# A change to a kernel

A Trainium2 kernel in raw Bass. Each change is traced through the code before it is run; then its result is given, and at the end why.

## The inputs

From the reference program:

~~~python
D_MODEL = 1024
BATCH = 1
SEQ = 256
DEPTH = 2
HEAD_DIM = 64
N_HEADS_A = 4
N_HEADS_B = 4
N_HEADS_C = 4
N_HEADS_D = 4
WA = N_HEADS_A * HEAD_DIM
WB = N_HEADS_B * HEAD_DIM
WC = N_HEADS_C * HEAD_DIM
WD = N_HEADS_D * HEAD_DIM
MIX_WIDTH = WA + WB + WC + WD
DIFF_HALF = HEAD_DIM // 2
Q_BLOCK = 128
MOBA_BLOCK = 256
MOBA_TOPK = 3
DSA_Q_RANK = 128
DSA_KV_RANK = 128
IDX_HEADS = 4
IDX_DIM = 64
DSA_TOPK_MAX = 256
T5_BUCKETS = 32
T5_MAX_DIST = 128
N_BIAS_HEADS = N_HEADS_A + N_HEADS_B + N_HEADS_D
D_FF = 2816
CONV_WIDTH = 3
EPS = 1e-6
NEG = -1e30
SPLIT_SIZES = (WA, WA, WA,
               WB, WB, WB,
               WC, WC, WC, N_HEADS_C, WC,
               DSA_Q_RANK, DSA_KV_RANK, IDX_DIM, IDX_HEADS)
IN_COLS = sum(SPLIT_SIZES)
kernel_name = "hybrid_parallel_heads_diff_moba_fox_dsa_convffn"
_drawn_inputs = setup_inputs
def setup_inputs(seed: int = 0) -> dict:
    key = jax.random.key(seed)
    ks = jax.random.split(key, 20)
    f32 = jnp.float32
    def nrm(k, shape, scale):
        return jax.random.normal(k, shape, f32) * scale
    return {
        "x": nrm(ks[0], (BATCH, SEQ, D_MODEL), 1.0),
        "c": nrm(ks[1], (BATCH, D_MODEL), 1.0),
        "w_ada": nrm(ks[2], (DEPTH, D_MODEL, 6 * D_MODEL), D_MODEL ** -0.5),
        "b_ada": nrm(ks[3], (DEPTH, 6 * D_MODEL), 0.02),
        "norm1_gain": 1.0 + nrm(ks[4], (DEPTH, D_MODEL), 0.02),
        "w_in": nrm(ks[5], (DEPTH, D_MODEL, IN_COLS), D_MODEL ** -0.5),
        "f_bias": 2.0 + nrm(ks[6], (DEPTH, N_HEADS_C), 0.5),
        "diff_lambda": nrm(ks[7], (DEPTH, 4, DIFF_HALF), 0.1),
        "diff_subln_gain": 1.0 + nrm(ks[8], (DEPTH, HEAD_DIM), 0.02),
        "w_dq_up": nrm(ks[9], (DEPTH, DSA_Q_RANK, WD), DSA_Q_RANK ** -0.5),
        "w_didx_q": nrm(ks[10], (DEPTH, DSA_Q_RANK, IDX_HEADS * IDX_DIM), DSA_Q_RANK ** -0.5),
        "w_dkv_up": nrm(ks[11], (DEPTH, DSA_KV_RANK, 2 * WD), DSA_KV_RANK ** -0.5),
        "w_out": nrm(ks[12], (DEPTH, MIX_WIDTH, D_MODEL), MIX_WIDTH ** -0.5),
        "t5_table": nrm(ks[13], (T5_BUCKETS, N_BIAS_HEADS), 0.5),
        "norm2_gain": 1.0 + nrm(ks[14], (DEPTH, D_MODEL), 0.02),
        "w_ffn_up": nrm(ks[15], (DEPTH, D_MODEL, 2 * D_FF), D_MODEL ** -0.5),
        "ffn_conv_w": nrm(ks[16], (DEPTH, CONV_WIDTH, 2 * D_FF), CONV_WIDTH ** -0.5),
        "ffn_conv_b": nrm(ks[17], (DEPTH, 2 * D_FF), 0.02),
        "w_ffn_down": nrm(ks[18], (DEPTH, D_FF, D_MODEL), D_FF ** -0.5),
        "final_gain": 1.0 + nrm(ks[19], (D_MODEL,), 0.02),
    }
def setup_inputs(seed=0):
    import zlib
    import numpy as np
    out = dict(_drawn_inputs(seed))
    spreads = {}
    factors = {'norm1_gain': 4.199,
     'diff_lambda': 3.941,
     'diff_subln_gain': 7.942,
     'norm2_gain': 2.919,
     'ffn_conv_b': 3.515,
     'final_gain': 2.887}
    for name, (base, spread) in spreads.items():
        noise = np.random.default_rng([zlib.crc32(name.encode()), seed]).standard_normal(out[name].shape)
        drawn = base * np.exp(spread * noise) if base else spread * noise
        out[name] = __import__('jax').numpy.asarray(drawn.astype(out[name].dtype))
    for name, factor in factors.items():
        out[name] = (out[name] * factor).astype(out[name].dtype)
    return out
~~~

## The kernel

This version passes the check below. Parts that the changes do not touch are left out, as marked.

~~~python
import math
from contextlib import ExitStack
import concourse.bass as bass
import numpy as np
from concourse import mybir
F32 = mybir.dt.float32
F32R = mybir.dt.float32r
ACT = mybir.ActivationFunctionType
ALU = mybir.AluOpType
AX = mybir.AxisListType
P = 128
EPS = 1e-6
BIG = 1e30
TAKEN = -3e38
D_MODEL, SEQ, DEPTH, D_FF = 1024, 256, 2, 2816
HEAD, HALF, HEADS = 64, 32, 4
GROUP = HEADS * HEAD
KT = D_MODEL // P
TT = SEQ // P
UC = 256
FT = D_FF // P
STEPS = FT // 2
BUCKETS, T5_MAX = 32, 128
TOPK = min(256, SEQ // 4)
C_FC = 9 * GROUP
IN_COLS = C_FC + HEADS + GROUP + 2 * P + HEAD + HEADS
TAIL = IN_COLS - C_FC
T_GC, T_LAT = HEADS, HEADS + GROUP
T_KIDX = T_LAT + 2 * P
T_WIDX = T_KIDX + HEAD
IN_UNITS = [("tail", 256, 256), ("tail", 512, TAIL - 512), ("tail", 0, 256)]
IN_UNITS += [(what, g, UC) for g in range(3) for what in "qkv"]
NI = len(IN_UNITS)
NO = D_MODEL // UC
PER_LAYER = NI + NO + 3 * STEPS
RAW = 3
MAPS = [(0, h, c) for h in range(4) for c in range(2)] + [(g, h, 0) for g in (1, 2, 3) for h in range(4)]
NM = len(MAPS)
SCALE = [HALF ** -0.5, HEAD ** -0.5, HEAD ** -0.5, HEAD ** -0.5]
# ... lines 40 to 42 left out
VROWS = [64 + 2 * FT, 4 * FT, 2 * FT + 2 * KT]
def bucket_rows():
    y = np.arange(384)
    dist = SEQ - 1 - y
    exact = BUCKETS // 2
    d = np.maximum(dist, 0)
    ratio = np.maximum(d, 1).astype(np.float32) / np.float32(exact)
    large = exact + (np.log(ratio) / np.float32(math.log(T5_MAX / exact)) * np.float32(BUCKETS - exact)).astype(np.int32)
    bucket = np.where(d < exact, d, np.minimum(large, BUCKETS - 1))
    rows = np.zeros((BUCKETS + 1, 384), np.float32)
    rows[bucket, y] = dist >= 0
    rows[BUCKETS] = dist < 0
    return rows
def direct_units():
    ada = [[("ada", l, u) for u in range(6 * D_MODEL // UC)] for l in range(DEPTH)]
    return ada[0][:8] + [("dsa", 0, 0)] + ada[0][8:] + ada[1] + [("dsa", 1, 0)]
def layer_schedule(l):
    s = []
    def unit(i, then=True):
        s.append(("unit", i, 0, KT))
        s.append(("evac", i))
        s.append(("split", i + RAW))
    def ada(la, u):
        return [("ada", la, u), ("ada_turn", la, u)]
    def maps(a, b):
        for m in range(a, b):
            if m < NM:
                s.append(("scores", m))
            if 0 <= m - 1 < NM:
                s.append(("softmax", m - 1))
            if 0 <= m - 2 < NM:
                s.append(("probs", m - 2))
            if 0 <= m - 4 < NM:
                s.append(("values", m - 4))
                if (m - 4) % 4 == 3:
                    s.append(("heads", (m - 4) // 4))
                if m - 4 == 7:
                    s.append(("subln", 0))
                if m - 4 == 9:
                    s.append(("subln_end", 0))
    late = [("ada", 0, u) for u in range(8, 24, 2)] if l == 0 else []
    fill = iter([("ada", 1, u) for u in range(0, 8, 2)] if l == 0 else [])
    def some(n):
        for _, e in zip(range(n), fill):
            s.extend([e, ("ada_turn",) + e[1:]])
    unit(0)
    unit(1)
    s.append(("latents", 0))
    unit(2)
    s.append(("latents_up", 0))
    unit(3)
    s.append(("forget", 0))
    s.append(("index", 0))
    unit(4)
    s.append(("forget_up", 0))
    s.append(("choose", 0))
    unit(5)
    s.append(("choose", 1))
    at = 0
    for i in range(6, NI):
        e = late.pop(0) if late else None
        if e:
            s.append(e)
        unit(i)
        if e:
            s.append(("ada_turn",) + e[1:])
        if i < 8:
            s.append(("choose", i - 4))
        if i >= 7:
            maps(at, at + 2)
            at += 2
    for e in late:
        s.append(e)
        maps(at, at + 1)
        at += 1
        s.append(("ada_turn",) + e[1:])
    maps(at, 14)
    s.append(("turn", 0))
    some(1)
    maps(14, 17)
    s.append(("turn", 1))
    some(1)
    maps(17, 18)
    s.append(("unit", NI, 0, 4))
    maps(18, 20)
    s.append(("unit", NI + 1, 0, 4))
    maps(20, 22)
    s.append(("turn", 2))
    some(1)
    maps(22, 23)
    s.append(("unit", NI, 4, 6))
    maps(23, 24)
    s.append(("unit", NI + 1, 4, 6))
    s.append(("turn", 3))
    some(1)
    for i in range(NI, NI + NO):
        s.append(("unit", i, 6 if i < NI + 2 else 0, KT))
        s.append(("resid", i - NI))
        if i > NI:
            s.append(("mean", i - NI - 1))
# ... lines 143 to 146 left out
def trunk(nc, x, c, w_ada, b_ada, norm1_gain, w_in, f_bias, diff_lambda, diff_subln_gain, w_dq_up,
          w_didx_q, w_dkv_up, w_out, t5_table, norm2_gain, w_ffn_up, ffn_conv_w, ffn_conv_b,
          w_ffn_down, final_gain, buckets, out):
    DIRECT = direct_units()
    DSLOTS = 3
# ... lines 152 to 154 left out
    with ExitStack() as ctx:
        def sb(name, shape, dt=F32):
            return ctx.enter_context(nc.sbuf_tensor(name, shape, dt))
        def sem(name):
            return ctx.enter_context(nc.semaphore(name))
        bank = [ctx.enter_context(nc.psum_tensor(f"bank{i}", [P, 512], F32)) for i in range(8)]
# ... lines 161 to 202 left out
        top8 = sb("top8", [P, 8])
# ... lines 204 to 206 left out
        score = sb("score", [P, 3, P])
        toeplitz = nc.dram_tensor("toeplitz", (3 * HEADS, 384), F32, kind="Internal").ap()
# ... lines 209 to 221 left out
        gate_c = tail[:, :, T_GC:T_GC + GROUP]
        flipped = qkT[:, :, :, :, :].rearrange("p g w h t -> p (g w h t)")[:, 0:3 * HEADS * SEQ].rearrange(
            "p (h k) -> p h k", k=SEQ)
        FLIP_BANKS = [1, 2, 3, 4, 5, 6]
# ... lines 226 to 251 left out
        mod_ready = sem("mod_ready")
# ... lines 253 to 255 left out
        x_new = sem("x_new")
# ... lines 257 to 268 left out
        up_read = sem("up_read")
# ... lines 270 to 276 left out
        lfw_ready = sem("lfw_ready")
# ... lines 278 to 281 left out
        low_ready = sem("low_ready")
# ... lines 283 to 289 left out
        idx_acc = sem("idx_acc")
        lat_inv = sem("lat_inv")
        ki_ready = sem("ki_ready")
        up_ready = sem("up_ready")
        gate_exp = sem("gate_exp")
# ... lines 295 to 308 left out
        dve_own = sem("dve_own")
        def unit_no(l, i):
            return PER_LAYER * l + i
        def wait_raw(eng, n):
            eng.wait_ge(raw_in[n % RAW], 16 * (n // RAW + 1))
        def ada_no(l, u):
            return 12 * l + u // 2
        def mlp_ada(l, j):
            return (l + 1, 8 + 2 * (j - 1)) if l + 1 < DEPTH and 1 <= j <= 8 else None
        def unit_width(i):
            return IN_UNITS[i][2] if i < NI else UC
        def unit_shape(i):
            return KT * unit_width(i)
        SC = HEADS + NM
        turn_order = []
        for st, i in [e[:2] for e in schedules[0]]:
# ... lines 325 to 328 left out
        NT = len(turn_order)
# ... lines 330 to 340 left out
        def wait_turned(eng, l, n, slack=0):
            kind, k = freed_by[n]
            if kind == "act":
                eng.wait_ge(pt_act, act_frees * l + k)
            elif kind == "dve":
                eng.wait_ge(pt_dve, dve_frees * l + k)
            else:
                eng.wait_ge(turn_lo, 4 * l + k + 1)
# ... lines 349 to 352 left out
                def rows(t, first, src, n):
                    sp.dma_start(rows_in[first:first + n, l, t, :], src.rearrange("(r n) -> r n", n=P)).then_inc(
                        rows_sem, 16)
# ... lines 356 to 392 left out
            def load_mlp(l, o, what, j):
                n = unit_no(l, NI + NO + o)
                sp.wait_ge(lo_done, n - RAW + 1)
                dst = raw[n % RAW]
                if what == "down":
                    src = w_ffn_down[l, j * UC:(j + 1) * UC, :].rearrange("(f p) n -> p f n", p=P)
                    dst = dst[:, :].rearrange("p (f n) -> p f n", f=2)
                else:
                    c0 = j * UC + (D_FF if what == "value" else 0)
                    src = w_ffn_up[l].rearrange("(k p) n -> p k n", p=P)[:, :, c0:c0 + UC]
                    dst = dst[:, :].rearrange("p (k n) -> p k n", k=KT)
                sp.dma_start(dst, src).then_inc(raw_in[n % RAW], 16)
# ... lines 405 to 448 left out
        def _(pool):
# ... lines 450 to 461 left out
                                    base=1 - P, pattern=[[1, P]], channel_multiplier=1).then_inc(consts, 1)
            for l in range(DEPTH):
                for e in schedules[l]:
                    if e[0] == "latents":
                        pool.wait_ge(lat_inv, l + 1)
                        nc.gpsimd.tensor_tensor(lat_ss[:, :], lat_ss[:, :], half[:, 0:4], ALU.pow).then_inc(lat_root, 1)
                    elif e[0] == "subln":
# ... lines 469 to 474 left out
                    elif e[0] == "choose" and e[1] == 0:
                        pool.wait_ge(idx_acc, 2 * HEADS * (l + 1))
                        nc.gpsimd.affine_select(out=score[:, 0::2, :], in_=score[:, 0::2, :], compare_op=ALU.is_ge,
                                                fill=-BIG, base=0, pattern=[[0, 2], [-1, P]],
# ... lines 479 to 498 left out
        def _(pe):
            def product3(dst, lhs, rhs, first, last, check=False):
                (lh, ll), (rh, rl) = lhs, rhs
                pe.matmul(dst, lh, rh, start=first, stop=False, skip_group_check=check)
                pe.matmul(dst, lh, rl, start=False, stop=False, skip_group_check=check)
                return pe.matmul(dst, ll, rh, start=False, stop=last, skip_group_check=check)
            def ada(l, u):
                n = ada_no(l, u)
                if n:
                    pe.wait_ge(mod_ready, n)
                for half in range(2):
                    a = direct_at[("ada", l, u + half)]
                    pe.wait_ge(direct_in[a % DSLOTS], direct_value(a))
                    w = direct[a % DSLOTS][:, :].rearrange("p (k n) -> p k n", k=KT)
                    for i in range(2):
                        for g in range(4):
                            k = 4 * i + g
                            mm = pe.matmul(bank[7][32 * g:32 * g + 32, half * UC:(half + 1) * UC], cond[:, k, :],
                                           w[:, k, :], start=(i == 0), stop=(i == 1))
                    mm.then_inc(direct_used, 1)
            def ada_turn(l, u):
                n = ada_no(l, u)
                pe.wait_ge(ada_rows, n + 1)
                for ct in range(4):
                    mm = pe.transpose(bank[7][:, ct * P:(ct + 1) * P], ada_row[:, ct * P:(ct + 1) * P], ident[:, :])
                mm.then_inc(ada_turned, 1)
            def direct_value(a):
                return 16 * sum(3 if DIRECT[b][0] == "dsa" else 1 for b in range(a % DSLOTS, a + 1, DSLOTS))
            def mean_of(n, p):
                pe.wait_ge(squares, 4 * n + p + 1)
                for k in (2 * p, 2 * p + 1):
                    mm = pe.matmul(bank[7][:, SEQ:2 * SEQ], mean_w[:, :], wide[:, k, :],
                                   start=(k == 0), stop=(k == KT - 1), skip_group_check=True)
                if p == KT // 2 - 1:
                    mm.then_inc(ms_ready, 1)
                    pe.wait_ge(ms_inv, n + 1)
            def mean_square(n):
                for p in range(KT // 2):
                    mean_of(n, p)
            def unit_product(l, i, bk, wait_act=None, k0=0, k1=KT):
                n = unit_no(l, i)
                pe.wait_ge(lo_done, n + 1)
                width = unit_width(i) if i < NI else UC
                wh = w_hi[n % RAW][:, 0:KT * width].rearrange("p (k n) -> p k n", k=KT)
                wl = w_lo[n % RAW][:, 0:KT * width].rearrange("p (k n) -> p k n", k=KT)
                token_rows = i < NI and IN_UNITS[i][0] in ("tail", "v")
                for t in range(2):
                    for k in range(k0, k1):
                        if wait_act is not None and t == 0:
                            pe.wait_ge(act_lo_ready, wait_act + k + 1)
                        s = slice(t * P, (t + 1) * P)
                        if token_rows:
                            mm = product3(bk[:, t * width:(t + 1) * width],
                                          (act_hi[:, k, s], act_lo[:, k, s]), (wh[:, k, :], wl[:, k, :]),
                                          k == 0 and t == 0, k == KT - 1, True)
                        else:
                            mm = product3(bk[:, t * SEQ:(t + 1) * SEQ], (wh[:, k, s], wl[:, k, s]),
                                          (act_hi[:, k, :], act_lo[:, k, :]), k == 0 and t == 0, k == KT - 1, True)
                return mm
# ... lines 558 to 585 left out
            def scores(l, m):
                s = SC * l + HEADS + m
                g, h, comp = MAPS[m]
                if m < 2:
                    pe.wait_ge(idx_relu, HEADS * l + HEADS - 1 + m)
                else:
                    pe.wait_ge(low_ready, 2 * (NM * l + m - 2) + 2)
                p0, width = ((h % 2) * HEAD + comp * HALF, HALF) if g == 0 else ((h % 2) * HEAD, HEAD)
                q = qkT[p0:p0 + width, g, 0, h // 2, :]
                k = qkT[p0:p0 + width, g, 1, h // 2, :]
                pe.matmul(bank[2 + s % 2][:, 0:P], q[:, 0:P], k[:, 0:P], start=True, stop=True)
                pe.matmul(bank[2 + s % 2][:, P:3 * P], q[:, P:2 * P], k, start=True, stop=True).then_inc(s_ready, 1)
            for l in range(DEPTH):
# ... lines 599 to 601 left out
                for e in schedules[l]:
                    st, i = e[0], e[1]
                    if st == "unit":
                        if l == 0 and i == 1:
                            pe.wait_ge(flip_read, 1)
                        if 2 <= i < NI + 2:
                            pe.wait_ge(in_read, NI * l + i - 1)
                        elif i >= NI + 2:
                            pe.wait_ge(x_new, 4 * (2 * l + 1) + i - NI - 1)
                        if i >= NI:
                            pe.wait_ge(turn_lo, 4 * l + e[3] // 2)
                        mm = unit_product(l, i, bank[i % 2], KT * norm if i == 0 else None, e[2], e[3])
                        if e[3] == KT:
                            mm.then_inc(unit_used, 1)
                    elif st == "mean":
# ... lines 617 to 645 left out
                        mm.then_inc(direct_used, 1)
                    elif st == "index":
                        pe.wait_ge(up_read, 4 * l + 4)
                        for h in range(HEADS):
                            s = SC * l + h
                            if h >= 2:
                                pe.wait_ge(idx_relu, HEADS * l + h - 1)
# ... lines 653 to 655 left out
                            pe.matmul(b[:, P:3 * P], qiT[r, h // 2, P:2 * P], kiT[r, :], start=True,
                                      stop=True).then_inc(s_ready, 1)
                    elif st == "forget_up":
                        pe.wait_ge(lf_ready, l + 1)
                        lf = fz[:, 3, :].rearrange("p (t h) -> p t h", t=TT)
                        pe.matmul(bank[7][:, 128:132], upto[:, 0:P], lf[:, 0, :], start=True, stop=True)
                        pe.matmul(bank[7][:, 132:136], upto[:, P:2 * P], lf[:, 0, :], start=True, stop=False)
                        pe.matmul(bank[7][:, 132:136], upto[:, 0:P], lf[:, 1, :], start=False,
                                  stop=True).then_inc(cum_ready, 1)
                        pe.wait_ge(lfw_ready, l + 1)
                        for h in range(HEADS):
                            b = bank[4 + h // 2][:, (h % 2) * SEQ:(h % 2 + 1) * SEQ]
                            pe.matmul(b, lf_wide[:, h, :], upto[:, :], start=True, stop=False)
# ... lines 669 to 706 left out
                def up(j, which):
                    o = 0 if j == 0 and which == 0 else 1 if j == 0 else 3 * j - 1 + which
                    if j > 0:
                        pe.wait_ge(conv_read, 2 * (STEPS * l + j - 1) + which + 1)
                    mm = unit_product(l, NI + NO + o, bank[which], KT * (norm + 1) if j == 0 and which == 0 else None)
                    mm.then_inc(unit_used, 1)
                    if which == 0 and mlp_ada(l, j):
                        ada(*mlp_ada(l, j))
# ... lines 715 to 746 left out
        def _(act):
            def split_hi(n, width=UC):
                wait_raw(act, n)
                if n >= RAW:
                    act.wait_ge(unit_used, n - RAW + 1)
                nc.scalar.activation(w_hi[n % RAW][:, 0:KT * width], raw[n % RAW][:, 0:KT * width],
                                     ACT.Copy).then_inc(hi_done, 1)
            def squares_of(n):
                for p in range(KT // 2):
                    act.wait_ge(x_new, 4 * n + p + 1)
                    nc.scalar.activation(wide[:, 2 * p:2 * p + 2, :], xT[:, 2 * p:2 * p + 2, :], ACT.Square).then_inc(
                        squares, 1)
            def take_rows(l, u):
                act.wait_ge(direct_used, direct_at[("ada", l, u + 1)] + 1)
                nc.scalar.activation(ada_row[:, :], bank[7][:, :], ACT.Copy).then_inc(ada_rows, 1)
            def root(n):
                act.wait_ge(ms_inv, n + 1)
                nc.scalar.activation(rstd[:, :], rstd[:, :], ACT.Sqrt).then_inc(rstd_ready, 1)
            def modulated(n, l, shift):
                for k in range(KT):
                    act.wait_ge(scaled, KT * n + k + 1)
                    nc.scalar.activation(act_hi[:, k, :], wide[:, k, :], ACT.Identity,
                                         bias=mod[:, l, shift + k:shift + k + 1]).then_inc(act_hi_ready, 1)
# ... lines 770 to 793 left out
            for l in range(DEPTH):
                if l > 0:
                    squares_of(2 * l)
                    root(2 * l)
                    for i in range(RAW):
                        split_hi(unit_no(l, i), unit_width(i))
                modulated(2 * l, l, 0)
                if l == 0:
                    for i, b in enumerate(FLIP_BANKS):
                        act.wait_ge(flip_ready, i + 1)
                        nc.scalar.activation(bias[:, 2 * i:2 * i + 2, :],
                                             bank[b][:, :].rearrange("p (h k) -> p h k", h=2), ACT.Copy).then_inc(
                            flip_read, 1)
                for e in schedules[l]:
# ... lines 808 to 812 left out
                    elif st == "evac":
                        kind, g, width = IN_UNITS[i]
                        act.wait_ge(unit_used, unit_no(l, i) + 1)
                        src = bank[i % 2][:, 0:2 * width].rearrange("p (t n) -> p t n", t=2)
                        if kind == "tail":
# ... lines 818 to 820 left out
                        else:
                            nc.scalar.activation(qkT[:, g, "qk".index(kind), :, :], src, ACT.Copy,
                                                 scale=-SCALE[g] if kind == "q" else 1.0).then_inc(in_read, 1)
                    elif st == "latents":
                        act.wait_ge(in_read, NI * l + 2)
                        nc.scalar.activation(ki_twice, tail[:, :, T_KIDX:T_KIDX + HEAD].unsqueeze(2).to_broadcast(
                            [P, TT, 2, HEAD]), ACT.Copy).then_inc(ki_ready, 1)
                        act.wait_ge(latT_ready, l + 1)
                        nc.scalar.activation(latT[:, :, :], bank[6][:, :].rearrange("p (w t) -> p w t", w=2),
                                             ACT.Copy).then_inc(latT_read, 1)
                        nc.scalar.activation(kiT[:, :], bank[4][:, 0:SEQ], ACT.Copy).then_inc(latT_read, 1)
                    elif st == "latents_up":
                        two = lambda b: bank[b][:, :].rearrange("p (t n) -> p t n", t=2)
                        act.wait_ge(up_ready, 3 * l + 1)
                        nc.scalar.activation(qkT[:, 3, 0, :, :], two(2), ACT.Copy, scale=-SCALE[3]).then_inc(up_read, 1)
                        act.wait_ge(up_ready, 3 * l + 2)
                        nc.scalar.activation(qiT[:, :, :], two(3), ACT.Copy,
                                             scale=HEAD ** -0.5 * HEADS ** -0.5).then_inc(up_read, 1)
                        act.wait_ge(up_ready, 3 * l + 3)
                        nc.scalar.activation(qkT[:, 3, 1, :, :], two(4), ACT.Copy).then_inc(up_read, 1)
                        act.wait_ge(direct_used, direct_at[("dsa", l, 0)] + 1)
                        nc.scalar.activation(v_sb[:, 3, :, :], two(5), ACT.Copy).then_inc(up_read, 1)
                    elif st == "forget":
                        act.wait_ge(fz_ready, 2 * l + 2)
                        nc.scalar.activation(fz[:, 1, :], fz[:, 1, :], ACT.Exp, scale=-1.0).then_inc(fe_ready, 1)
                        nc.scalar.activation(gate_c, gate_c, ACT.Exp,
                                             scale=-1.0).then_inc(gate_exp, 1)
                        act.wait_ge(fe_ready, 2 * l + 1)
                        nc.scalar.activation(fz[:, 1, :], fz[:, 1, :], ACT.Ln, bias=one[:, :]).then_inc(fe_ready, 1)
                    elif st == "index":
                        for h in range(HEADS):
                            act.wait_ge(s_ready, SC * l + h + 1)
                            if h >= 2:
                                act.wait_ge(idx_acc, 2 * (HEADS * l + h - 1))
                            nc.scalar.activation(relu[h % 2], bank[2 + h % 2][:, 0:384].rearrange("p (b k) -> p b k", b=3),
                                                 ACT.Relu).then_inc(idx_relu, 1)
                    elif st == "forget_up":
                        act.wait_ge(cum_ready, 2 * l + 1)
                        nc.scalar.activation(ncq[:, :], bank[7][:, 128:128 + TT * HEADS], ACT.Copy,
                                             scale=-1.0).then_inc(ncq_ready, 1)
                        act.wait_ge(ncq_ready, l + 1)
                        act.wait_ge(cum_ready, 2 * l + 2)
# ... lines 863 to 898 left out
                def last_tap(j, which):
                    o = which if j == 0 else 3 * j - 1 + which
                    act.wait_ge(unit_used, first + o + 1)
                    if j > 0:
                        act.wait_ge(prod_done, STEPS * l + j)
                    for f in range(2):
                        ch = which * FT + 2 * j + f
                        nc.scalar.activation(conv[:, which, f, :], bank[which][:, f * SEQ:(f + 1) * SEQ], ACT.Identity,
                                             scale=vec[:, l, V_W2 + ch:V_W2 + ch + 1],
                                             bias=vec[:, l, V_CB + ch:V_CB + ch + 1]).then_inc(tap_ready, 1)
# ... lines 909 to 921 left out
                    if j > 0:
                        act.wait_ge(unit_used, first + 3 * j + 2)
                    nc.scalar.activation(mlp_hi[:, :, :], prod, ACT.Copy).then_inc(mlp_hi_ready, 1)
            squares_of(2 * DEPTH)
            root(2 * DEPTH)
            for t in range(TT):
                for q in range(2):
# ... lines 929 to 932 left out
        def _(dve):
            count = [0]
            def own(ins):
                count[0] += 1
                ins.then_inc(dve_own, 1)
                dve.wait_ge(dve_own, count[0])
            def split_lo(n, width=UC):
                dve.wait_ge(hi_done, n + 1)
                s = slice(0, KT * width)
                nc.vector.tensor_tensor(w_lo[n % RAW][:, s], raw[n % RAW][:, s], w_hi[n % RAW][:, s].bitcast(F32),
                                        ALU.subtract).then_inc(lo_done, 1)
            def inverse(n):
                dve.wait_ge(ms_ready, n + 1)
                own(nc.vector.tensor_scalar(rstd[:, :], bank[7][:, SEQ:2 * SEQ], EPS, None, ALU.add))
                nc.vector.reciprocal(rstd[:, :], rstd[:, :]).then_inc(ms_inv, 1)
            def modulated(n, l, which):
                dve.wait_ge(rstd_ready, n + 1)
                shift = 3 * KT * which
                def low_half(k):
                    dve.wait_ge(act_hi_ready, KT * n + k + 1)
                    nc.vector.scalar_tensor_tensor(act_lo[:, k, :], wide[:, k, :], mod[:, l, shift + k:shift + k + 1],
                                                   act_hi[:, k, :].bitcast(F32), ALU.add, ALU.subtract).then_inc(
                        act_lo_ready, 1)
                for k in range(KT):
                    nc.vector.scalar_tensor_tensor(wide[:, k, :], xT[:, k, :], amp[:, which, k:k + 1], rstd[:, :],
                                                   ALU.mult, ALU.mult).then_inc(scaled, 1)
                    if k >= 2:
                        low_half(k - 2)
                low_half(KT - 2)
                low_half(KT - 1)
            def residual(l, gate, p, src):
                for k in range(2):
                    kt = 2 * p + k
                    ins = nc.vector.scalar_tensor_tensor(xT[:, kt, :], src[:, k * SEQ:(k + 1) * SEQ],
                                                         mod[:, l, gate * KT + kt:gate * KT + kt + 1], xT[:, kt, :],
                                                         ALU.mult, ALU.add)
                ins.then_inc(x_new, 1)
            def take_mod(l, u):
                n = ada_no(l, u)
                dve.wait_ge(ada_turned, n + 1)
                s = slice(2 * u, 2 * u + 4)
                nc.vector.tensor_reduce(mod[:, l, s], bank[7][:, :].rearrange("p (c g r) -> p c g r", g=4, r=32)[:, :, :, 0],
                                        AX.X, ALU.add).then_inc(mod_ready, 1)
                dve.wait_ge(mod_ready, n + 1)
                nc.vector.tensor_tensor(mod[:, l, s], mod[:, l, s], vec[:, l, V_BADA + 2 * u:V_BADA + 2 * u + 4],
                                        ALU.add).then_inc(mod_done, 1)
            def amplitudes(l, which):
                v = V_N2 if which else V_N1
                own(nc.vector.scalar_tensor_tensor(amp[:, which, :], mod[:, l, KT * (3 * which + 1):KT * (3 * which + 2)],
                                                   1.0, vec[:, l, v:v + KT], ALU.add, ALU.mult))
# ... lines 983 to 1004 left out
            for l in range(DEPTH):
                if l > 0:
                    inverse(2 * l)
                    dve.wait_ge(mod_done, 12 * (l + 1))
                    amplitudes(l, 0)
                modulated(2 * l, l, 0)
                for i in range(RAW):
                    split_lo(unit_no(l, i), unit_width(i))
                for e in schedules[l]:
                    st, i = e[0], e[1]
                    if st == "split":
                        split_lo(unit_no(l, i), unit_width(i))
                    elif st == "ada_turn":
                        take_mod(e[1], e[2])
                    elif st == "latents":
                        dve.wait_ge(in_read, NI * l + 2)
                        for t in range(TT):
                            for w in range(2):
# ... lines 1023 to 1029 left out
                        own(nc.vector.tensor_scalar(lat_ss[:, :], lat_ss[:, :], 1.0 / P, EPS, ALU.mult, ALU.add))
                        nc.vector.reciprocal(lat_ss[:, :], lat_ss[:, :]).then_inc(lat_inv, 1)
                        dve.wait_ge(lat_root, l + 1)
                        for t in range(TT):
# ... lines 1034 to 1037 left out
                    elif st == "forget":
                        dve.wait_ge(in_read, NI * l + 3)
                        own(nc.vector.tensor_tensor(fz[:, 0, :].rearrange("p (t h) -> p t h", t=TT), tail[:, :, 0:HEADS],
                                                    fb[:, l, :].unsqueeze(1).to_broadcast([P, TT, HEADS]), ALU.add))
                        nc.vector.scalar_tensor_tensor(fz[:, 1, :], fz[:, 0, :], -1.0, fz[:, 0, :], ALU.mult, ALU.max).then_inc(fz_ready, 1)
                        nc.vector.tensor_scalar(fz[:, 2, :], fz[:, 0, :], 0.0, None, ALU.min).then_inc(fz_ready, 1)
                        dve.wait_ge(fe_ready, 2 * l + 2)
                        nc.vector.tensor_tensor(fz[:, 3, :], fz[:, 2, :], fz[:, 1, :], ALU.subtract).then_inc(lf_ready, 1)
                        dve.wait_ge(gate_exp, l + 1)
                        own(nc.vector.tensor_scalar(gate_c, gate_c, 1.0, None, ALU.add))
                        own(nc.vector.reciprocal(gate_c, gate_c))
                    elif st == "index":
                        for h in range(HEADS):
                            dve.wait_ge(idx_relu, HEADS * l + h + 1)
                            if h:
                                dve.wait_ge(idx_acc, 2 * (HEADS * l + h))
                            for t, b in ((0, slice(0, 1)), (1, slice(1, 3))):
                                w = tail[:, t, T_WIDX + h:T_WIDX + h + 1]
                                if h == 0:
                                    nc.vector.tensor_scalar(score[:, b, :], relu[0][:, b, :], w, None,
                                                            ALU.mult).then_inc(idx_acc, 1)
                                else:
                                    nc.vector.scalar_tensor_tensor(score[:, b, :], relu[h % 2][:, b, :], w,
                                                                   score[:, b, :], ALU.mult, ALU.add).then_inc(idx_acc, 1)
                    elif st == "choose":
                        if i == 0:
                            dve.wait_ge(score_masked, l + 1)
                        for _ in range(TOPK // 8 // 4):
                            for b in (slice(0, 1), slice(1, 3)):
                                part = score[:, b, :].rearrange("p b k -> p (b k)")
                                own(nc.vector.max(top8[:, :], part))
                                own(nc.vector.match_replace(part, top8[:, :], part, TAKEN))
                        if i == 3:
                            nc.vector.tensor_scalar(score[:, :, :], score[:, :, :], TAKEN / 2, BIG, ALU.is_gt,
                                                    ALU.mult).then_inc(chosen, 1)
                    elif st == "softmax":
                        g, h, comp = MAPS[i]
# ... lines 1075 to 1080 left out
                        else:
                            dve.wait_ge(own_ready, 8 * l + 4 * (g - 2) + h + 1)
                            biases = own_bias[:, h, 0, :], own_bias[:, h, 1:3, :]
                        if i >= 3:
                            dve.wait_ge(t_ready, NT * l + turn_no[("probs", i - 3)] + 1)
                        s = bank[2 + i % 2][:, 0:384].rearrange("p (b k) -> p b k", b=3)
                        nc.vector.tensor_tensor_reduce(soft[i % 3][:, 0, :], s[:, 0, :], biases[0], 1.0, 3e38, ALU.add,
                                                       ALU.min, low[:, i % 3, 0:1]).then_inc(low_ready, 1)
                        nc.vector.tensor_tensor_reduce(soft[i % 3][:, 1:3, :], s[:, 1:3, :], biases[1], 1.0, 3e38,
                                                       ALU.add, ALU.min, low[:, i % 3, 1:2]).then_inc(low_ready, 1)
                    elif st == "probs":
                        n = turn_no[("probs", i)]
# ... lines 1093 to 1142 left out
                    elif st == "resid":
                        if i == 0:
                            dve.wait_ge(mod_done, 12 * (l + 1))
                            amplitudes(l, 1)
                        dve.wait_ge(unit_used, unit_no(l, NI + i) + 1)
                        residual(l, 2, i, bank[(NI + i) % 2])
                first = unit_no(l, NI + NO)
                inverse(2 * l + 1)
                modulated(2 * l + 1, l, 1)
# ... lines 1152 to 1166 left out
                for j in range(STEPS):
# ... lines 1168 to 1176 left out
                    dve.wait_ge(conv_read, 2 * (STEPS * l + j) + 2)
                    nc.vector.tensor_tensor(prod, silu, conv[:, 1, :, :], ALU.mult).then_inc(prod_done, 1)
                    split_lo(first + (3 * j + 4 if j < STEPS - 1 else 3 * STEPS - 1))
                    dve.wait_ge(mlp_hi_ready, STEPS * l + j + 1)
                    nc.vector.tensor_tensor(mlp_lo[:, :, :], prod, mlp_hi[:, :, :].bitcast(F32),
                                            ALU.subtract).then_inc(mlp_lo_ready, 1)
                for p in range(KT // 2):
                    if p < 3:
                        dve.wait_ge(down_ready, 3 * l + p + 1)
                    else:
                        dve.wait_ge(unit_used, unit_no(l + 1, 0))
                    residual(l, 5, p, bank[3 + p])
            inverse(2 * DEPTH)
            dve.wait_ge(rstd_ready, 2 * DEPTH + 1)
            for k in range(KT):
                nc.vector.scalar_tensor_tensor(wide[:, k, :], xT[:, k, :], vec[:, 0, V_FIN + k:V_FIN + k + 1],
                                               rstd[:, :], ALU.mult, ALU.mult).then_inc(fin_ready, 1)
def kernel(**inputs):
    import concourse.bacc as bacc
# ... lines 1196 to 1202 left out
    args = [nc.dram_tensor(n, a.shape, mybir.dt.from_np(a.dtype), kind="ExternalInput").ap() for n, a in arrays.items()]
    args.append(nc.dram_tensor("out_0", (1, SEQ, D_MODEL), F32, kind="ExternalOutput").ap())
# ... lines 1205 to 1208 left out
~~~

## The check

Each version is built for the chip and then run in the instruction-level simulator with its race detector on. The run must end, and the outputs must be finite and agree with the reference within bounds. A version can fail by a data race, a semaphore race, a deadlock, NaN or inf, wrong values, a read of memory that it has not written, or a refusal by the build. The simulator fills memory that was never written with NaN and refuses most reads of bytes that still belong to an earlier tile.

## Change 1, to the kernel above

~~~diff
--- before.py
+++ after.py
@@ -58,85 +58,76 @@
     return ada[0][:8] + [("dsa", 0, 0)] + ada[0][8:] + ada[1] + [("dsa", 1, 0)]
 def layer_schedule(l):
     s = []
-    def unit(i, then=True):
-        s.append(("unit", i, 0, KT))
-        s.append(("evac", i))
-        s.append(("split", i + RAW))
-    def ada(la, u):
-        return [("ada", la, u), ("ada_turn", la, u)]
-    def maps(a, b):
-        for m in range(a, b):
-            if m < NM:
-                s.append(("scores", m))
-            if 0 <= m - 1 < NM:
-                s.append(("softmax", m - 1))
-            if 0 <= m - 2 < NM:
-                s.append(("probs", m - 2))
-            if 0 <= m - 4 < NM:
-                s.append(("values", m - 4))
-                if (m - 4) % 4 == 3:
-                    s.append(("heads", (m - 4) // 4))
-                if m - 4 == 7:
-                    s.append(("subln", 0))
-                if m - 4 == 9:
-                    s.append(("subln_end", 0))
     late = [("ada", 0, u) for u in range(8, 24, 2)] if l == 0 else []
-    fill = iter([("ada", 1, u) for u in range(0, 8, 2)] if l == 0 else [])
-    def some(n):
-        for _, e in zip(range(n), fill):
-            s.extend([e, ("ada_turn",) + e[1:]])
-    unit(0)
-    unit(1)
-    s.append(("latents", 0))
-    unit(2)
-    s.append(("latents_up", 0))
-    unit(3)
-    s.append(("forget", 0))
-    s.append(("index", 0))
-    unit(4)
-    s.append(("forget_up", 0))
-    s.append(("choose", 0))
-    unit(5)
-    s.append(("choose", 1))
-    at = 0
-    for i in range(6, NI):
-        e = late.pop(0) if late else None
-        if e:
-            s.append(e)
-        unit(i)
-        if e:
-            s.append(("ada_turn",) + e[1:])
-        if i < 8:
-            s.append(("choose", i - 4))
-        if i >= 7:
-            maps(at, at + 2)
-            at += 2
-    for e in late:
-        s.append(e)
-        maps(at, at + 1)
-        at += 1
-        s.append(("ada_turn",) + e[1:])
-    maps(at, 14)
-    s.append(("turn", 0))
-    some(1)
-    maps(14, 17)
-    s.append(("turn", 1))
-    some(1)
-    maps(17, 18)
-    s.append(("unit", NI, 0, 4))
-    maps(18, 20)
+    fill = [("ada", 1, u) for u in range(0, 8, 2)] if l == 0 else []
+    choose = [("choose", r) for r in range(TOPK // 8)]
+    scored, turned = [], []
+    at = [0]
+    def values(ms):
+        for m in ms:
+            s.append(("values", m))
+            if m % 4 == 3:
+                s.append(("heads", m // 4))
+            if m == 7:
+                s.append(("subln", 0))
+            if m == 9:
+                s.append(("subln_end", 0))
+    def maps(n):
+        nonlocal scored, turned
+        for m in scored:
+            s.append(("probs", m))
+        values(turned)
+        turned = scored
+        scored = list(range(at[0], min(at[0] + n, NM)))
+        at[0] += len(scored)
+        for m in scored:
+            s.append(("scores", m))
+        for m in scored:
+            s.append(("softmax", m))
+    for i in range(NI):
+        ada = late.pop(0) if i >= 4 and late else None
+        if ada:
+            s.append(ada)
+        s += [("unit", i, 0, KT), ("evac", i)]
+        if ada:
+            s.append(("ada_turn",) + ada[1:])
+        if i == 1:
+            s += [("split", 4), ("latents_norm", 0)]
+        if i == 2:
+            s += [("latents", 0), ("split", 5), ("forget", 0)]
+        if i == 3:
+            s.append(("latents_up", 0))
+        if i == 4:
+            s += [("forget_up", 0), ("index", 0), ("index", 1)]
+        if i == 5:
+            s += [("index", 2), ("index", 3)]
+        if i >= 5:
+            maps(2)
+        if i not in (1, 2):
+            s.append(("split", i + RAW))
+        if i >= 5 and choose:
+            s.append(choose.pop(0))
+    s += choose
+    maps(2)
+    s += [("turn", 0), ("turn", 1), ("unit", NI, 0, 4)]
+    s += fill[0:1]
+    maps(2)
+    s += [("ada_turn",) + e[1:] for e in fill[0:1]]
     s.append(("unit", NI + 1, 0, 4))
-    maps(20, 22)
-    s.append(("turn", 2))
-    some(1)
-    maps(22, 23)
-    s.append(("unit", NI, 4, 6))
-    maps(23, 24)
-    s.append(("unit", NI + 1, 4, 6))
-    s.append(("turn", 3))
-    some(1)
+    maps(2)
+    s += [("turn", 2), ("unit", NI + 2, 0, 4)]
+    s += fill[1:2]
+    maps(0)
+    s += [("ada_turn",) + e[1:] for e in fill[1:2]]
+    s += [("unit", NI, 4, 6), ("unit", NI + 1, 4, 6), ("unit", NI + 2, 4, 6)]
+    maps(0)
+    s += fill[2:3]
+    s += [("turn", 3)]
+    s += [("ada_turn",) + e[1:] for e in fill[2:3]]
+    s += fill[3:4]
+    s += [("ada_turn",) + e[1:] for e in fill[3:4]]
     for i in range(NI, NI + NO):
-        s.append(("unit", i, 6 if i < NI + 2 else 0, KT))
+        s.append(("unit", i, 6 if i < NI + 3 else 0, KT))
         s.append(("resid", i - NI))
         if i > NI:
             s.append(("mean", i - NI - 1))
@@ -311,6 +302,8 @@
             return PER_LAYER * l + i
         def wait_raw(eng, n):
             eng.wait_ge(raw_in[n % RAW], 16 * (n // RAW + 1))
+        def unit_bank(i):
+            return bank[i % 2 if i < NI else i - NI]
         def ada_no(l, u):
             return 12 * l + u // 2
         def mlp_ada(l, j):
@@ -462,7 +455,7 @@
                                     base=1 - P, pattern=[[1, P]], channel_multiplier=1).then_inc(consts, 1)
             for l in range(DEPTH):
                 for e in schedules[l]:
-                    if e[0] == "latents":
+                    if e[0] == "latents_norm":
                         pool.wait_ge(lat_inv, l + 1)
                         nc.gpsimd.tensor_tensor(lat_ss[:, :], lat_ss[:, :], half[:, 0:4], ALU.pow).then_inc(lat_root, 1)
                     elif e[0] == "subln":
@@ -607,10 +600,10 @@
                         if 2 <= i < NI + 2:
                             pe.wait_ge(in_read, NI * l + i - 1)
                         elif i >= NI + 2:
-                            pe.wait_ge(x_new, 4 * (2 * l + 1) + i - NI - 1)
+                            pe.wait_ge(low_ready, 2 * NM * (l + 1))
                         if i >= NI:
                             pe.wait_ge(turn_lo, 4 * l + e[3] // 2)
-                        mm = unit_product(l, i, bank[i % 2], KT * norm if i == 0 else None, e[2], e[3])
+                        mm = unit_product(l, i, unit_bank(i), KT * norm if i == 0 else None, e[2], e[3])
                         if e[3] == KT:
                             mm.then_inc(unit_used, 1)
                     elif st == "mean":
@@ -646,7 +639,7 @@
                         mm.then_inc(direct_used, 1)
                     elif st == "index":
                         pe.wait_ge(up_read, 4 * l + 4)
-                        for h in range(HEADS):
+                        for h in (i,):
                             s = SC * l + h
                             if h >= 2:
                                 pe.wait_ge(idx_relu, HEADS * l + h - 1)
@@ -657,6 +650,8 @@
                                       stop=True).then_inc(s_ready, 1)
                     elif st == "forget_up":
                         pe.wait_ge(lf_ready, l + 1)
+                        if l == 0:
+                            pe.wait_ge(mod_ready, 5)
                         lf = fz[:, 3, :].rearrange("p (t h) -> p t h", t=TT)
                         pe.matmul(bank[7][:, 128:132], upto[:, 0:P], lf[:, 0, :], start=True, stop=True)
                         pe.matmul(bank[7][:, 132:136], upto[:, P:2 * P], lf[:, 0, :], start=True, stop=False)
@@ -795,9 +790,9 @@
                 if l > 0:
                     squares_of(2 * l)
                     root(2 * l)
-                    for i in range(RAW):
-                        split_hi(unit_no(l, i), unit_width(i))
                 modulated(2 * l, l, 0)
+                if l > 0:
+                    split_hi(unit_no(l, 2), unit_width(2))
                 if l == 0:
                     for i, b in enumerate(FLIP_BANKS):
                         act.wait_ge(flip_ready, i + 1)
@@ -821,10 +816,11 @@
                         else:
                             nc.scalar.activation(qkT[:, g, "qk".index(kind), :, :], src, ACT.Copy,
                                                  scale=-SCALE[g] if kind == "q" else 1.0).then_inc(in_read, 1)
-                    elif st == "latents":
+                    elif st == "latents_norm":
                         act.wait_ge(in_read, NI * l + 2)
                         nc.scalar.activation(ki_twice, tail[:, :, T_KIDX:T_KIDX + HEAD].unsqueeze(2).to_broadcast(
                             [P, TT, 2, HEAD]), ACT.Copy).then_inc(ki_ready, 1)
+                    elif st == "latents":
                         act.wait_ge(latT_ready, l + 1)
                         nc.scalar.activation(latT[:, :, :], bank[6][:, :].rearrange("p (w t) -> p w t", w=2),
                                              ACT.Copy).then_inc(latT_read, 1)
@@ -843,12 +839,12 @@
                     elif st == "forget":
                         act.wait_ge(fz_ready, 2 * l + 2)
                         nc.scalar.activation(fz[:, 1, :], fz[:, 1, :], ACT.Exp, scale=-1.0).then_inc(fe_ready, 1)
-                        nc.scalar.activation(gate_c, gate_c, ACT.Exp,
-                                             scale=-1.0).then_inc(gate_exp, 1)
+                        nc.scalar.activation(gate_c, gate_c, ACT.Tanh,
+                                             scale=0.5).then_inc(gate_exp, 1)
                         act.wait_ge(fe_ready, 2 * l + 1)
                         nc.scalar.activation(fz[:, 1, :], fz[:, 1, :], ACT.Ln, bias=one[:, :]).then_inc(fe_ready, 1)
                     elif st == "index":
-                        for h in range(HEADS):
+                        for h in (i,):
                             act.wait_ge(s_ready, SC * l + h + 1)
                             if h >= 2:
                                 act.wait_ge(idx_acc, 2 * (HEADS * l + h - 1))
@@ -922,6 +918,9 @@
                     if j > 0:
                         act.wait_ge(unit_used, first + 3 * j + 2)
                     nc.scalar.activation(mlp_hi[:, :, :], prod, ACT.Copy).then_inc(mlp_hi_ready, 1)
+                if l + 1 < DEPTH:
+                    for i in range(2):
+                        split_hi(unit_no(l + 1, i), unit_width(i))
             squares_of(2 * DEPTH)
             root(2 * DEPTH)
             for t in range(TT):
@@ -1008,7 +1007,7 @@
                     dve.wait_ge(mod_done, 12 * (l + 1))
                     amplitudes(l, 0)
                 modulated(2 * l, l, 0)
-                for i in range(RAW):
+                for i in range(RAW) if l == 0 else (2,):
                     split_lo(unit_no(l, i), unit_width(i))
                 for e in schedules[l]:
                     st, i = e[0], e[1]
@@ -1016,7 +1015,7 @@
                         split_lo(unit_no(l, i), unit_width(i))
                     elif st == "ada_turn":
                         take_mod(e[1], e[2])
-                    elif st == "latents":
+                    elif st == "latents_norm":
                         dve.wait_ge(in_read, NI * l + 2)
                         for t in range(TT):
                             for w in range(2):
@@ -1044,10 +1043,9 @@
                         dve.wait_ge(fe_ready, 2 * l + 2)
                         nc.vector.tensor_tensor(fz[:, 3, :], fz[:, 2, :], fz[:, 1, :], ALU.subtract).then_inc(lf_ready, 1)
                         dve.wait_ge(gate_exp, l + 1)
-                        own(nc.vector.tensor_scalar(gate_c, gate_c, 1.0, None, ALU.add))
-                        own(nc.vector.reciprocal(gate_c, gate_c))
+                        own(nc.vector.tensor_scalar(gate_c, gate_c, 0.5, 0.5, ALU.mult, ALU.add))
                     elif st == "index":
-                        for h in range(HEADS):
+                        for h in (i,):
                             dve.wait_ge(idx_relu, HEADS * l + h + 1)
                             if h:
                                 dve.wait_ge(idx_acc, 2 * (HEADS * l + h))
@@ -1062,12 +1060,11 @@
                     elif st == "choose":
                         if i == 0:
                             dve.wait_ge(score_masked, l + 1)
-                        for _ in range(TOPK // 8 // 4):
-                            for b in (slice(0, 1), slice(1, 3)):
-                                part = score[:, b, :].rearrange("p b k -> p (b k)")
-                                own(nc.vector.max(top8[:, :], part))
-                                own(nc.vector.match_replace(part, top8[:, :], part, TAKEN))
-                        if i == 3:
+                        for b in (slice(0, 1), slice(1, 3)):
+                            part = score[:, b, :].rearrange("p b k -> p (b k)")
+                            own(nc.vector.max(top8[:, :], part))
+                            own(nc.vector.match_replace(part, top8[:, :], part, TAKEN))
+                        if i == TOPK // 8 - 1:
                             nc.vector.tensor_scalar(score[:, :, :], score[:, :, :], TAKEN / 2, BIG, ALU.is_gt,
                                                     ALU.mult).then_inc(chosen, 1)
                     elif st == "softmax":
@@ -1081,7 +1078,9 @@
                         else:
                             dve.wait_ge(own_ready, 8 * l + 4 * (g - 2) + h + 1)
                             biases = own_bias[:, h, 0, :], own_bias[:, h, 1:3, :]
-                        if i >= 3:
+                        if i < 3:
+                            dve.wait_ge(idx_acc, 2 * HEADS * (l + 1))
+                        else:
                             dve.wait_ge(t_ready, NT * l + turn_no[("probs", i - 3)] + 1)
                         s = bank[2 + i % 2][:, 0:384].rearrange("p (b k) -> p b k", b=3)
                         nc.vector.tensor_tensor_reduce(soft[i % 3][:, 0, :], s[:, 0, :], biases[0], 1.0, 3e38, ALU.add,
@@ -1145,7 +1144,7 @@
                             dve.wait_ge(mod_done, 12 * (l + 1))
                             amplitudes(l, 1)
                         dve.wait_ge(unit_used, unit_no(l, NI + i) + 1)
-                        residual(l, 2, i, bank[(NI + i) % 2])
+                        residual(l, 2, i, unit_bank(NI + i))
                 first = unit_no(l, NI + NO)
                 inverse(2 * l + 1)
                 modulated(2 * l + 1, l, 1)
@@ -1180,6 +1179,9 @@
                     dve.wait_ge(mlp_hi_ready, STEPS * l + j + 1)
                     nc.vector.tensor_tensor(mlp_lo[:, :, :], prod, mlp_hi[:, :, :].bitcast(F32),
                                             ALU.subtract).then_inc(mlp_lo_ready, 1)
+                if l + 1 < DEPTH:
+                    for i in range(2):
+                        split_lo(unit_no(l + 1, i), unit_width(i))
                 for p in range(KT // 2):
                     if p < 3:
                         dve.wait_ge(down_ready, 3 * l + p + 1)
~~~

### Trace

**Step 1. The diff by hunk.**
- `layer_schedule`: new event order. `latents_norm` is split from `latents`, `index` becomes four events, `choose` becomes `TOPK // 8` = 8 events, and maps go in pairs. `forget` moves to unit 2 and `forget_up` moves before `index`.
- `unit_bank`: units 12 to 15 use banks 0 to 3.
- Pool: the pow moves to `latents_norm`.
- PE: units from 14 wait `low_ready`, not `x_new`. `index` does one head. `forget_up` adds `mod_ready >= 5` in layer 0 only.
- ACT: splits of the next layer's units 0 and 1 move to the layer end. `latents` is divided. The gate uses Tanh.
- DVE: matching splits, gate formula, one round per `choose`, an `idx_acc` wait for softmax 0 to 2, and `residual` on `unit_bank`.

**Step 2. Map counts.** NI = 12 and NM = 20. Call k of `maps` scores 2k-2 and 2k-1, takes probs 2k-4 and 2k-3, and values 2k-6 and 2k-5. Calls 1 to 7 are at i = 5..11, so map 13 is scored there. Calls 8, 9 and 10 reach 19. The first `maps(0)` does probs 18, 19 and values 16, 17; the second does values 18, 19. Heads 2 finish at map 11 in call 8, before turns 0 and 1. Heads 3 finish at map 15 in call 10, before turn 2. Heads 4 finish before turn 3. All maps are covered.

**Step 3. Banks 2 and 3 for output units.** Could unit 14 overwrite unread scores? It waits `low_ready >= 2 * NM * (l + 1)`, which is 40 in layer 0. Softmax gives two per map, so all 20 have been read. Softmax 19 waits for the transpose of probs 16, which PE does in call 10 before unit 14, so there is no cycle. The partial products start only at `k == 0 and t == 0`, and later parts add in the same bank. `unit_used` rises only at `e[3] == KT`, in order 12, 13, 14, 15. `residual` reads the same banks.

**Step 4. Index heads.** SC = 24, so heads 0..3 use banks 2, 3, 2, 3. Heads 2 and 3 wait `idx_relu` 1 and 2. Score maps 0 and 1 wait `idx_relu` 3 and 4 in layer 0. DVE head h waits `idx_acc >= 2h`. All of these hold with the heads separated. Softmax 0..2 additionally waits `idx_acc` 8, already produced earlier on DVE.

**Step 5. Choose.** 64 // 8 = 8 rounds, both tile slices each; before it was 4 times 2. Seven go at i = 5..11 and the last follows, before softmax 16. `chosen` rises at i == 7. Which event the consumer of `chosen` is attached to is left out.

**Step 6. Gate.** 0.5 * tanh(g/2) + 0.5 equals 1 / (1 + exp(-g)). ACT reads and writes `gate_c` in place and DVE waits `gate_exp`. The operands are legal fp32 SBUF.

**Step 7. Splits across layers.** PER_LAYER = 12 + 4 + 33 = 49. `split_hi(49)` waits `unit_used >= 47` and `split_hi(50)` waits 48, neither needing the coming residual. DVE waits `hi_done` 50 and 51. In layer 1 the remaining unit is 51, waiting `unit_used >= 49`. Counts stay in order 49, 50, 51, then 52 from the schedule. No slot is reused early.

**Step 8. Bank 7 at `forget_up`, layer 0.** `ada(0, 8)` now stands before unit 4, and its turn before `forget_up`. Does DVE still read bank 7? `pe.wait_ge(mod_ready, 5)` closes this, since `ada_no(0, 8)` = 4 and its reduction gives count 5. Whether ACT's `ncq` read precedes `ada(0, 10)` rests on left-out PE lines: the old order also had no printed wait there.

**Step 9. Banks 4 and 5 at `forget_up`.** ACT's `latents_up` reads `two(4)` and `two(5)`, raising `up_read` to 4l+3 and 4l+4. Formerly PE met `index` first, with `pe.wait_ge(up_read, 4 * l + 4)`, then unit 4, then `forget_up`, which writes `bank[4 + h // 2]`. Now `forget_up` comes before `index` on PE. What replaces that wait?

- `lf_ready`: DVE raises it after `fe_ready` from ACT's `forget`. That event now precedes `latents_up` in ACT's order (i = 2 against i = 3), so it no longer covers those reads.
- Unit 4 waits `in_read >= 12l + 3`, the evacuation of unit 2, and `lo_done` for unit 4. Both come from before `latents_up`.
- Layer 0: `mod_ready` 5 needs `ada_turned`, which needs `ada_rows` 5, an ACT copy placed after `latents_up` if taken at the turn event. ACT is strict FIFO, so this plausibly orders layer 0.
- Layer 1: the `mod_ready` wait is absent and there is no ada event in the schedule.

**Step 10. The remaining link, `lfw_ready`.** PE waits it before the bank 4 write. Its producer is left out. ACT cannot be it within `forget_up`, since it waits `cum_ready` 2l+2 right after `ncq`, and the `forget` block has no such write. If DVE writes `lf_wide` at `forget_up`, its earlier `split` 6 waits `hi_done` from ACT after `latents_up`, and that would order the reads. If Pool writes it after `lf_ready`, nothing does. DVE's printed forget branch leads straight to its index branch without that write, and Pool has unprinted lines near `subln`, so Pool fits better.

**Step 11. The conflict followed.** In layer 1, PE finishes the latent products, runs unit 4, then starts a matmul in bank 4, while ACT's copies from banks 4 and 5 have no printed ordering against it. Their `up_read` is waited only afterwards, at `index`. The Trainium skill's "PSUM — Partial Sum Buffer" requires guarding by bank and quadrant; different engines on one bank are not arbitrated. Unit 4's length makes a late read unlikely in time, yet supplies no order.

**Step 12. Weighing.** Counts, splits, gate and output banks hold. The weak place is the write of banks 4 and 5 that moved ahead of its `up_read` wait, with a substitute in layer 0 only. The forecast is a data race in layer 1, tempered by the unprinted writer of `lf_wide`. A deadlock through the unprinted consumer of `chosen` ranks second.

Verdict before the run: it fails with a data race (chance of passing: 36 in 100).

### Result

The version failed with a data race.

~~~text
PsumBankConflict: PSUM bank conflict (core 0): PE WRITE(bank4) and the earlier Activation READ(bank4) both use PSUM bank 4, partitions 0-31, and nothing orders them: the earlier instruction is Activation instruction #303 and engine PE is only synchronized with Activation instructions through #299.
Prior Instruction I-7440 : ACT Activation wait:S[up_ready]>=6 out=[dt.float32@qkT_set+3584:[[4096, 128], [1, 512]]] in=[dt.float32@bank4_set:[[512, 128], [1, 512]], 0, 1, 0] func=ActivationFunctionType.Copy  update:S[up_read]++1
Current Instruction I-4209 :  PE Matmult wait:S[lfw_ready]>=2 out=[dt.float32@bank4_set:[[512, 128], [1, 256]]] in=[dt.float32@upto_set:[[256, 128], [1, 256]], dt.float32@work_set+1024:[[2304, 128], [1, 128]]] start_tensor_calc=True stop_tensor_calc=False tile_size=(128, 128) tile_position=(0, 0) 
~~~

## Trying a fix

Step 9 found this fault. `up_ready>=6` marks layer 1's `two(4)` copy, ACT #303; PE, ordered through #299 only, passes `lfw_ready>=2` and overwrites bank 4. Bank 5 is exposed likewise. A repair must make `forget_up` wait `up_read` at `4 * l + 4`; `4 * l + 3` would omit bank 5.

~~~diff
--- before.py
+++ after.py
@@ -658,4 +658,5 @@
                         pe.matmul(bank[7][:, 132:136], upto[:, 0:P], lf[:, 1, :], start=False,
                                   stop=True).then_inc(cum_ready, 1)
+                        pe.wait_ge(up_read, 4 * l + 4)
                         pe.wait_ge(lfw_ready, l + 1)
                         for h in range(HEADS):
~~~

In layer 1 the new wait asks for 8, so PE starts the head matmuls after all four `latents_up` copies, including those from banks 4 and 5. ACT needs for them only `up_ready` and `direct_used` from PE's earlier `latents_up`, so no cycle arises. The remaining risk is a later fault in layer 1 that this conflict hid, since its schedule lacks the ada events of layer 0; a pass is more likely. Chance of passing: 80 in 100.

The patched version passed the check.

The run confirms that the added wait closes the reported conflict and that nothing else fails; the patched version was not run on a chip. It cures the fault and keeps the new schedule. It gives up letting heads 0 and 1, in bank 4, start before bank 5's copy ends. The "must" before the patch is too strict: a wait at `4 * l + 3` before heads 0 and 1 and one at `4 * l + 4` before heads 2 and 3 would order both banks as well. The wait could equally stand directly after `lfw_ready`. The forecast's source of `up_ready`, and the branch of PE that raises `direct_used`, rest on left-out lines.

## Why change 1 failed

The rule comes from the message and from the skill page on PSUM: PE and ACT must be ordered per bank and quadrant. Before the change `index` stood ahead of `forget_up` on PE, so its `up_read` wait protected these writes by program order. A chip has no guard: if they overlap it raises `PSUM_COLLISION` and the reads mostly return wrong data, and a matmul that runs first would overwrite unread keys. Whether they meet in time on a chip was not tried.

The trace in hindsight. Steps 9 to 11 decided it, with the right banks, copies and layer. Step 10 guessed the writer of `lf_wide` from left-out lines; the message settles that waiting on it does not order ACT's reads, though not which engine writes it. Step 9's layer 0 ordering also leans on left-out ACT lines. The pass of the patched version settles, for the simulator, the doubts about `chosen` in step 5 and the `ncq` read in step 8. The deadlock ranked second in step 12 is absent from the patched version, which keeps that schedule.

To carry over. When a schedule change moves an event ahead of another on one engine, list the waits that the moved event used to inherit from the other, and check for every layer that each access is still ordered, by a wait or an explicit drain or through a chain of them, after the earlier accesses that it conflicts with; in PSUM these include all accesses by another engine to the same bank and quadrant.
